# A change to a kernel

A Trainium2 kernel in Tile. Each change is traced through the code before it is run; then its result is given, and at the end why.

## The inputs

From the reference program:

~~~python
D_MODEL = 1024
BATCH = 1
SEQ = 1024
DEPTH = 2
DEC_BATCH = 8
DEC_SEQ = 16
PAST_LEN = 1024
CHUNK = 64
N_A = DEPTH // 2
N_B = DEPTH - N_A
N_MEM = 256
DA_HEADS = 4
DA_QK = 64
DA_V = 2 * DA_QK
DA_W = DA_HEADS * DA_V
SW_HEADS = 8
SW_KV = 2
SW_GROUP = SW_HEADS // SW_KV
SW_HD = 64
SW_W = SW_HEADS * SW_HD
WINDOW = 128
MEM_HEADS = 4
MEM_HD = 128
MEM_W = MEM_HEADS * MEM_HD
MIX_W = DA_W + MEM_W
A_SIZES = (DA_HEADS * 2 * DA_QK, DA_HEADS * 2 * DA_QK, DA_W, DA_W, MEM_W, MEM_W)
B_SIZES = (SW_W, SW_W, MEM_W, MEM_W)
ROPE_THETA = 500000.0
ROT_FRAC = 4
Q_BLOCK = 128
DN_ALPHA = (2 * DEPTH) ** 0.25
DN_BETA = (8 * DEPTH) ** -0.25
LN_EPS = 1e-5
NEG = -1e30
kernel_name = "yoco_diffattn_swa_sink_stream_step"
_drawn_inputs = setup_inputs
def setup_inputs(seed: int = 0) -> dict:
    key = jax.random.key(seed)
    ks = jax.random.split(key, 24)
    def nrm(k, shape, scale=1.0):
        return jax.random.normal(k, shape, jnp.float32) * scale
    wr = min(WINDOW, PAST_LEN)
    return {
        "x_prompt": nrm(ks[0], (BATCH, SEQ, D_MODEL)),
        "x_sample": nrm(ks[1], (DEC_BATCH, DEC_SEQ, D_MODEL)),
        "mem_prompt": nrm(ks[2], (BATCH, N_MEM, D_MODEL)),
        "cache_diff_k": nrm(ks[3], (N_A, DEC_BATCH, PAST_LEN, DA_HEADS, 2, DA_QK)),
        "cache_diff_v": nrm(ks[4], (N_A, DEC_BATCH, PAST_LEN, DA_HEADS, DA_V)),
        "cache_swa_k": nrm(ks[5], (DEC_BATCH, wr, SW_KV, SW_HD)),
        "cache_swa_v": nrm(ks[6], (DEC_BATCH, wr, SW_KV, SW_HD)),
        "cache_mem_k": nrm(ks[7], (DEPTH, DEC_BATCH, N_MEM, MEM_HEADS, MEM_HD)),
        "cache_mem_v": nrm(ks[8], (DEPTH, DEC_BATCH, N_MEM, MEM_HEADS, MEM_HD)),
        "w_in_a": nrm(ks[9], (N_A, D_MODEL, sum(A_SIZES)), D_MODEL ** -0.5),
        "lam_q1": nrm(ks[10], (N_A, DA_QK), 0.1),
        "lam_k1": nrm(ks[11], (N_A, DA_QK), 0.1),
        "lam_q2": nrm(ks[12], (N_A, DA_QK), 0.1),
        "lam_k2": nrm(ks[13], (N_A, DA_QK), 0.1),
        "diff_norm_g": 1.0 + nrm(ks[14], (N_A, DA_V), 0.02),
        "w_in_b": nrm(ks[15], (N_B, D_MODEL, sum(B_SIZES)), D_MODEL ** -0.5),
        "sinks": nrm(ks[16], (N_B, SW_HEADS), 0.5),
        "w_kv_shared": nrm(ks[17], (D_MODEL, 2 * SW_KV * SW_HD), D_MODEL ** -0.5),
        "w_mem_kv": nrm(ks[18], (DEPTH, D_MODEL, 2 * MEM_W), D_MODEL ** -0.5),
        "w_out": nrm(ks[19], (DEPTH, MIX_W, D_MODEL), MIX_W ** -0.5 * DN_BETA),
        "ln_g": 1.0 + nrm(ks[20], (DEPTH, D_MODEL), 0.02),
        "ln_b": nrm(ks[21], (DEPTH, D_MODEL), 0.02),
    }
def setup_inputs(seed=0):
    import zlib
    import numpy as np
    out = dict(_drawn_inputs(seed))
    spreads = {}
    factors = {'cache_mem_k': 3.276,
     'lam_q1': 200.0,
     'lam_k1': 2.707,
     'lam_q2': 54.448,
     'lam_k2': 8.695,
     'diff_norm_g': 95.085,
     'sinks': 64.0}
    for name, (base, spread) in spreads.items():
        noise = np.random.default_rng([zlib.crc32(name.encode()), seed]).standard_normal(out[name].shape)
        drawn = base * np.exp(spread * noise) if base else spread * noise
        out[name] = __import__('jax').numpy.asarray(drawn.astype(out[name].dtype))
    for name, factor in factors.items():
        out[name] = (out[name] * factor).astype(out[name].dtype)
    return out
~~~

## The kernel

This version passes the check below. Parts that the changes do not touch are left out, as marked.

~~~python
import collections
import math
import numpy as np
import concourse.bass as bass
import concourse.tile as tile
from concourse import mybir
from concourse._compat import with_exitstack
F32 = mybir.dt.float32
F32R = mybir.dt.float32r
AF = mybir.ActivationFunctionType
ALU = mybir.AluOpType
AX = mybir.AxisListType
PSUM = bass.MemoryType.PSUM
D = 1024
NK = 8
NT = 9
NPT = 8
DB = 8
NEG = -float(2.0 ** 100)
TOP = float(np.finfo(np.float32).max)
ALPHA = 4 ** 0.25
EPS = 1e-5
LAM_INIT = 0.8 - 0.6 * math.exp(-0.3 * 0)
MEM_SCALE = 128 ** -0.5
QK_SCALE = 0.125
LAG = 3
TIE = False
PROMPT = 4000
ORDER = [
[('gA', 0), ('kvA', 1), ('gA', 1), ('M', 0, 0), ('mq0', 1), ('M', 0, 1), ('mq0', 0), ('mq0', 2), ('mq0', 3), ('M', 1, 0), ('M', 1, 1), ('mg0', 0), ('mg0', 1), ('mg0', 2), ('mg0', 3)], [('gs', 0), ('gs', 1), ('mq1', 0), ('mq1', 1), ('mq1', 2), ('gs', 2), ('gs', 3), ('mg1', 0), ('mq1', 3), ('mg1', 3), ('mg1', 1), ('mg1', 2)]]
HEADS = [1, 2]
URGENT = 4000
RAWS = {"wraw": 3, "draw": 4, "ev": 2}
RATES = {('A', 0): (1.0, 3.5, 4), ('A', 1): (0.8, 1.76, 4), ('m', 0): (1.6, 3.25, 7), ('B', 0): (2.17, 2.16, 5), ('B', 1): (0.9, 3.0, 4), ('m', 1): (1.32, 2.18, 5)}
DECODE = 1.76
DECODE_FIRST = (8, 0, 1, 2, 3, 4, 5, 6, 7)
START = 0.8
POOLS = 5
BUILD = 2.53
class Side:
    def __init__(self, gen, done):
        self.gen, self.done, self.need, self.due = gen, done, None, 0.0
    def advance(self, n):
        self.due += n
        while self.due >= 1:
            self.due -= 1
            if self.need is None or self.need in self.done:
                self.need = next(self.gen, None)
    def flush(self):
        for _ in self.gen:
            pass
class Kernel:
    def __init__(self, ctx, tc, d):
        self.tc, self.nc, self.d = tc, tc.nc, d
        pool = lambda name, bufs, **kw: ctx.enter_context(tc.tile_pool(name=name, bufs=bufs, **kw))
        self.one = pool("one", 1)
        self.two = pool("two", 2)
        self.wpool = pool("wpool", 8)
        self.dram = pool("dram", 1, space=bass.MemoryType.DRAM)
        self.psum = pool("psum", 2, space=PSUM)
        self.uid, self.tiles = 0, {}
        self.fillers, self.done = collections.deque(), set()
        self.plan, self.loaded = [], {}
        self.recent, self.last = collections.deque(maxlen=LAG), None
        self.urgent = self.held = False
        self.rate = self.credit = 0.0
        self.turns = 0
        self.count, self.key, self.wz = 0, None, {}
    def nm(self, s):
        self.uid += 1
        return f"{s}_{self.uid}"
    def take(self, pool, shape, dt, tag, bufs):
        x = pool.tile(shape, dt, tag=tag, name=self.nm(tag), bufs=bufs)
        self.tiles[x.tensor.name] = tag, bufs, pool is self.psum
        return x
    def t1(self, shape, tag, dt=F32):
        return self.take(self.one, shape, dt, tag, 1)
    def t2(self, shape, tag, dt=F32, bufs=None):
        bufs = bufs or 2
        return self.take(self.two, shape, dt, tag, bufs)
    def ps(self, tag):
        bufs = {"pj": 2, "sc": 2, "tp": 2, "dc": 1, "do": 1}[tag]
        return self.take(self.psum, [128, 512], F32, tag, bufs)
    def split(self, hi, lo, src, eh="act", el="dve"):
        nc = self.nc
        if eh == "act":
            nc.scalar.copy(hi, src)
        else:
            nc.vector.tensor_copy(hi, src)
        (nc.vector if el == "dve" else nc.gpsimd).tensor_tensor(lo, src, hi, op=ALU.subtract)
    def load(self, tag, src):
        raw = self.t2([128, 512], tag, bufs=RAWS[tag])[:, :math.prod(src.shape[1:])]
        if len(src.shape) == 3:
            raw = raw.rearrange("p (a b) -> p a b", b=src.shape[2])
        self.nc.sync.dma_start(raw, src)
        return raw
    def load_split(self, hi, lo, tag, src, eh="act", el="dve"):
        self.split(hi, lo, self.load(tag, src), eh, el)
    def mm(self, *args, **kw):
        self.last = self.nc.tensor.matmul(*args, **kw).ins.name
    def tr(self, out, in_):
        k = in_.shape[0]
        self.last = self.nc.tensor.transpose(out, in_, self.ident[:k, :k]).ins.name
    def mm3(self, out, lh, ll, rh, rl, start=True, stop=True):
        self.mm(out, lh, rh, start=start, stop=False)
        self.mm(out, lh, rl, start=False, stop=False)
        self.mm(out, ll, rh, start=False, stop=stop)
    def background(self, name, gen):
        self.fillers.append((name, gen))
    def step(self):
        while self.fillers:
            if next(self.fillers[0][1], self) is not self:
                return True
            self.done.add(self.fillers.popleft()[0])
        return False
    def dose(self):
        if not self.urgent:
            self.recent.append(self.last)
        self.credit += DECODE if self.urgent else self.rate
        if not self.urgent and not self.held:
            self.steps()
    def steps(self):
        while self.credit >= 1:
            self.credit -= 1
            self.step()
    def first(self, gen, offset):
        while True:
            self.urgent = True
            with self.tc.high_priority(offset=offset):
                x = next(gen, self)
            self.urgent = False
            self.steps()
            if x is self:
                return
            yield x
    def need(self, name):
        while name not in self.done:
            self.step()
    def finish(self, *names):
        while self.fillers and not (names and all(x in self.done for x in names)):
            self.step()
    def fmm(self, *args, **kw):
        ins = self.nc.tensor.matmul(*args, **kw).ins
        if self.recent and TIE:
            order = mybir.DependencyInfo(mybir.DependencyClass.NoSync, mybir.DependencyReason.DATA)
            self.tc.add_manual_dep(ins, self.recent[0], order, reason="background")
    def phase(self, key):
        if self.key != key:
            self.key = key
            if key:
                self.rate, self.dec_rate, self.depth = RATES[key]
    def pipe(self, units, dec, builds):
        live, units = [], iter(units)
        while True:
            new = []
            if len(live) < self.depth:
                new = [f() for f in [next(units, None)] if f]
            if not live and not new:
                return
            self.count += len(new)
            self.held = True
            old, live = live, []
            for g in new + old:
                with self.tc.high_priority(offset=PROMPT):
                    on = next(g, self) is not self
                if on:
                    live.append(g)
                self.steps()
            self.held = False
            new = [g for g in live if g in new]
            live = live[len(new):] + live[:len(new)]
            dec.advance(self.dec_rate)
            builds.advance(BUILD)
    def since(self, n):
        while self.count < n:
            yield
    def side(self, gen):
        return Side(gen, self.done)
# ... lines 179 to 191 left out
    def setup(self):
# ... lines 193 to 230 left out
        self.mix = [[self.dram.tile([128, 512], F32, name=f"mix{l}_{t}") for t in range(NT)] for l in range(2)]
        self.q = [self.dram.tile([512, NT * 128], F32, name=f"q{l}") for l in range(2)]
        self.od = [self.dram.tile([128, 256], F32, name=f"od{p}") for p in range(2)]
        self.om = [self.dram.tile([128, 512], F32, name=f"om{l}") for l in range(2)]
        self.mixm = [[self.dram.tile([128, 4, 256], F32, name=f"mixm{l}_{pr}") for pr in range(4)] for l in range(2)]
        self.x1 = [self.dram.tile([128, 1024], F32, name=f"x1_{t}") for t in range(NT)]
        self.pre = {}
        kv = ((("kvA", 0), 256), (("kvA", 1), 256), (("kvB", 0), 128))
        self.kT = {k: self.dram.tile([n, NT * 128], F32, name=f"kT_{k[0]}_{k[1]}") for k, n in kv}
        self.v = {k: self.dram.tile([128, NT, n], F32, name=f"v_{k[0]}_{k[1]}") for k, n in kv}
    def load_x(self):
        self.TT = [self.t1([128, NK, NT * 128], x, F32R) for x in ("th", "tl")]
        self.T = [[x[:, :, t * 128:(t + 1) * 128] for x in self.TT] for t in range(NT)]
        for t in DECODE_FIRST:
            th, tl = self.T[t]
            for c in range(2):
                k = slice(4 * c, 4 * c + 4)
                raw = self.t2([128, 4, 128], "P0" if c else "kh", bufs=3 - c)
                self.nc.sync.dma_start(raw, self.d["xT"][t][:, k, :])
                self.split(th[:, k, :], tl[:, k, :], raw, "act", "dve")
    def weights(self, key, n=NK):
        while len(self.loaded.get(key, ((),))[0]) < n:
            self.preload(1)
        return self.loaded.pop(key)
    def planned(self, key, src):
        per = 512 // src.shape[2]
        self.plan += [(key, src[:, k:k + per, :]) for k in range(0, src.shape[1], per)]
    def preload(self, n, el="pool"):
        for key, src in self.plan[:n]:
            h, lo = (self.take(self.wpool, [128, 512], F32R, x, 8) for x in ("wh", "wl"))
            c = src.shape[2]
            view = lambda x: x.rearrange("p (a b) -> p a b", b=c)
            self.load_split(view(h), view(lo), "wraw", src, "act", el)
            w = self.loaded.setdefault(key, ([], []))
            for x, y in ((h, w[0]), (lo, w[1])):
                y += [x[:, j * c:(j + 1) * c] for j in range(src.shape[1])]
        del self.plan[:n]
    def product_T(self, w, tok):
        acc = self.ps("pj")[:, 0:384]
        for k in range(NK):
            self.fmm(acc, w[0][k], self.TT[0][:, k, tok], start=(k == 0), stop=False)
            self.fmm(acc, w[0][k], self.TT[1][:, k, tok], start=False, stop=False)
            self.fmm(acc, w[1][k], self.TT[0][:, k, tok], start=False, stop=(k == NK - 1))
            if k < NK - 1:
                yield
        return acc
# ... lines 277 to 321 left out
    def load_q(self, l, pair, t):
        self.need((("q", l), t // 3))
        x = self.t2([128, 256], "ldq").rearrange("p (a b) -> p a b", b=128)
        src = self.q[l][pair * 128:(pair + 1) * 128, t * 128:(t + 1) * 128].rearrange("(c d) t -> d c t", d=64)
        for i in range(2):
            self.nc.sync.dma_start(x[64 * i:64 * i + 64], src)
        qh, ql = self.q_tiles()
        self.split(qh, ql, x, "act", "pool")
        return [(qh[:, c], ql[:, c]) for c in range(2)]
    def load_q8(self, l, j):
        x = self.t2([128, 256], "ldq8", bufs=1).rearrange("p (a b) -> p a b", b=128)
        src = self.q[l][j * 256:(j + 1) * 256, NPT * 128:].rearrange("(h r) t -> r h t", r=128)
        self.nc.sync.dma_start(x, src)
        return x
    def reload_T(self, key, tag, tok, bufs=2, n=1):
        w = tok.stop - tok.start
        x = self.t2([128, 256], tag, bufs=bufs)[:, :n * w].rearrange("p (a b) -> p a b", b=w)
        for i in range(n):
            self.nc.sync.dma_start(x[:, i, :], self.pre[(*key[:-1], key[-1] + i), "T"][:, tok])
        return x
    def proj(self, t, w, n=512):
        th, tl = self.T[t]
        acc = self.ps("pj")
        mm = self.fmm
        for k in range(NK):
            mm(acc[:, :n], th[:, k, :], w[0][k], start=(k == 0), stop=False)
            mm(acc[:, :n], th[:, k, :], w[1][k], start=False, stop=False)
            mm(acc[:, :n], tl[:, k, :], w[0][k], start=False, stop=(k == NK - 1))
            if k < NK - 1:
                yield
        return acc
    def rope(self, x, t, n):
        nc = self.nc
        r = x[:, :, 0:16]
        tb = self.t2([128, n, 16], "ropeb", bufs=1)
        c = self.rc[:, t, :].unsqueeze(1).unsqueeze(1).broadcast_to([128, n, 2, 8])
        s0 = self.rs[:, t, 0:8].unsqueeze(1).broadcast_to([128, n, 8])
        s1 = self.rs[:, t, 8:16].unsqueeze(1).broadcast_to([128, n, 8])
        nc.gpsimd.tensor_tensor(tb[:, :, 0:8], x[:, :, 8:16], s0, op=ALU.mult)
        nc.gpsimd.tensor_tensor(tb[:, :, 8:16], x[:, :, 0:8], s1, op=ALU.mult)
        r4 = r.rearrange("p a (c b) -> p a c b", b=8)
        nc.gpsimd.tensor_tensor(r4, r4, c, op=ALU.mult)
        nc.gpsimd.tensor_tensor(r, r, tb, op=ALU.add)
    def gate(self, u, g):
        self.nc.scalar.activation(u, g, AF.Tanh, scale=0.5)
        self.nc.vector.scalar_tensor_tensor(u, u, 1.0, g, op0=ALU.add, op1=ALU.mult)
    def scratch(self, key, t, n):
        return self.pre.setdefault((key, t), self.dram.tile([128, n], F32, name=f"pre_{key[0]}_{key[1]}_{t}"))
    def load_k(self, key, rows, tok, x):
        w = tok.stop - tok.start
        for i in range(2):
            self.nc.sync.dma_start(x[64 * i:64 * i + 64, :w], self.kT[key][rows, tok])
        return x[:, :w]
    def load_v(self, key, t, n, cols, x):
        w = cols.stop - cols.start
        x = x[:, :n * w].rearrange("p (a b) -> p a b", b=w)
        self.nc.sync.dma_start(x, self.v[key][:, t:t + n, cols])
        return x
    def reload_cols(self, key, t, u):
        y = self.t2([128, 256], "ldu")[:, :u.stop - u.start]
        self.nc.sync.dma_start(y, self.pre[key, t][:, u])
        return y
    def evac(self, ev, acc, t, n):
        self.nc.scalar.copy(ev[:, :n * 64], acc[:, :n * 64])
        self.rope(ev[:, :n * 64].rearrange("p (a b) -> p a b", b=64), t, n)
        return n * 64
# ... lines 388 to 416 left out
    def load_k8(self, key, n):
        x = self.t2([128, 256], "ldq8", bufs=1)[:, :n * 128].rearrange("p (a b) -> p a b", b=128)
        self.nc.sync.dma_start(x, self.kT[key][:, NPT * 128:].rearrange("(h r) t -> r h t", r=128))
        return x
    def store_T(self, dst, src):
        n = src.shape[1]
        x = self.t2([128, 256], "mraw")[:, :n]
        self.nc.vector.transpose(x, src)
        for i in range(4):
            rows = slice(32 * i, 32 * i + 32)
            self.nc.sync.dma_start(dst.rearrange("(j c) t -> c j t", c=32)[:, :, rows], x[rows].rearrange("c (j r) -> c j r", r=32))
    def q_tiles(self):
        return [self.t2([128, 2, 128], x, F32R, bufs=2) for x in ("qh", "ql")]
    def stack_k(self, dst, x):
        self.nc.scalar.copy(dst, x)
        self.nc.gpsimd.tensor_tensor(dst[64:128], x[64:128], dst[64:128], op=ALU.subtract)
    def diff_prompt(self, p, h, t, built):
# ... lines 434 to 441 left out
        for c in range(2):
            nh = (n + 511) // 512
            scs = []
            m2 = self.t2([128, 2], "m2", bufs=3)
            for i in range(nh):
                kn = min(512, n - 512 * i)
# ... lines 448 to 452 left out
                if i == nh - 1:
                    nc.vector.memset(sc[0:64, kn - 64:kn], NEG)
                nc.vector.tensor_reduce(m2[:, i:i + 1], sc[:, :kn], axis=AX.X, op=ALU.max, negate=True)
                scs.append((sc, kn))
            nmx = m2[:, 0:1]
            if nh == 2:
                nc.vector.tensor_tensor(nmx, nmx, m2[:, 1:2], op=ALU.min)
            pt = self.t2([128, 1024], f"P{c}", bufs=2 - c)
            st = self.t2([128, 2], f"s{c}", bufs=2)
            for i, (sc, kn) in enumerate(scs):
                nc.scalar.activation(pt[:, 512 * i:512 * i + kn], sc[:, :kn], AF.Exp, bias=nmx, accum_out=st[:, i:i + 1])
            if nh == 2:
                nc.vector.tensor_tensor(st[:, 0:1], st[:, 0:1], st[:, 1:2], op=ALU.add)
            P.append(pt)
            s.append(st[:, 0:1])
        yield
        r1 = self.t2([128, 1], "r1", bufs=2)
# ... lines 470 to 474 left out
        A = P[0]
# ... lines 476 to 495 left out
    def split_T(self, blocks):
        n = len(blocks)
        tp = self.ps("tp").rearrange("p (a b) -> p a b", b=128)
        for j, x in enumerate(blocks):
            self.tr(tp[:, j, :], x)
        self.dose()
        ah = self.t2([128, 4, 128], "ah", F32R)
        al = self.t2([128, 4, 128], "al", F32R)
        self.split(ah[:, :n], al[:, :n], tp[:, :n], "act", "dve")
        return ah[:, :n], al[:, :n]
    def head_rms(self, out, o, gu, junk, x=""):
        nc = self.nc
        ss = self.t2([128, 2], "ss" + x, bufs=2)
        nc.vector.tensor_scalar(junk, o, -(2.0 ** 65), 2.0 ** 65, op0=ALU.max, op1=ALU.min)
        nc.scalar.activation(junk, junk, AF.Square, scale=2.0 ** -34, accum_out=ss[:, 0:1])
        rr = self.t2([128, 1], "rr" + x, bufs=2)
        nc.vector.tensor_scalar(rr, ss[:, 0:1], 2.0 ** 60, 2.0 ** 61, op0=ALU.min, op1=ALU.mult)
        nc.vector.tensor_scalar(rr, rr, EPS, None, op0=ALU.add)
        nc.gpsimd.tensor_tensor(rr, rr, self.nhalf[:, 0:1], op=ALU.pow)
        nc.vector.tensor_scalar(ss[:, 1:2], ss[:, 0:1], 2.0 ** 60, None, op0=ALU.is_lt)
        nc.vector.tensor_tensor(rr, rr, ss[:, 1:2], op=ALU.mult)
        nc.vector.scalar_tensor_tensor(out, o, rr, gu, op0=ALU.mult, op1=ALU.mult)
    def qbd_tile(self):
        x = self.t1([128, 512], "qbd", F32R)
        self.nc.gpsimd.memset(x.bitcast(F32), 0.0)
        return x
    def blocks(self, x, off, sb, sh):
        x = x[:, off:off + 16]
        return bass.AP(x.tensor, x.offset, [x.ap[0], [sb, 2], [sh, 2], [1, 16]])
    def add_parts(self, out, o, x, nm):
        self.nc.vector.tensor_tensor_reduce(out, o, x, -1.0, TOP, ALU.add, ALU.min, nm)
    def dk_tiles(self, n=512):
        return [self.t2([128, 512], x, F32R, bufs=4)[:, :n] for x in ("dkh", "dkl")]
    def p_tile(self, dt=F32):
        return self.t2([128, 512], "dP", dt, bufs=3)
    def raw_split(self, src, eh="act", el="dve"):
        h, lo = self.dk_tiles()
        self.turns += 1
        self.load_split(h, lo, "draw", src, eh, "pool" if self.turns % POOLS == 0 else el)
        return h, lo
    def diff_dec_units(self, p):
        c = {}
        return ([lambda bp=bp: self.diff_dec_s(p, bp, c) for bp in range(4)],
                [lambda bp=bp: self.diff_dec_v(p, bp, c) for bp in range(4)])
    def diff_dec_s(self, p, bp, c):
# ... lines 541 to 562 left out
        P = [None, None]
# ... lines 564 to 570 left out
        nc.vector.tensor_reduce(sn[:, 64:80], sn[:, 0:64].rearrange("p (x k) -> p k x", k=16), axis=AX.X, op=ALU.add)
        nc.vector.tensor_reduce(nm[:, 2:3], sn[:, 64:80], axis=AX.X, op=ALU.max, negate=True)
        nc.scalar.activation(Pn[:, 0:16], sn[:, 64:80], AF.Exp, bias=nm[:, 2:3], accum_out=st[:, 2:3])
        yield
# ... lines 575 to 600 left out
        for b in range(2):
            r = [slice(64 * b + 32 * i, 64 * b + 32 * i + 32) for i in range(2)]
            for i in range(2):
                x, w = P[i], nm[:, 4 + i:5 + i]
                at, of = r[i], r[1 - i]
                nc.scalar.activation(y[at], x[of], AF.Copy, scale=w[of])
                nc.vector.scalar_tensor_tensor(P[0][at], x[at], w[at], y[at], op0=ALU.mult, op1=ALU.add)
            w = nm[:, 6:7]
            nc.scalar.activation(z[r[0]], Pn[r[1], 0:16], AF.Copy, scale=w[r[1]])
# ... lines 610 to 613 left out
    def diff_dec_v(self, p, bp, c):
        nc = self.nc
        P = c[bp]
        at = self.ps("dc")
        av = at.rearrange("p (f j b x) -> p j b f x", f=2, b=2, x=32)
        for j in range(4):
            self.tr(av[:, j], P[:, j * 128:(j + 1) * 128])
        self.dose()
        aT = [self.p_tile(F32R).rearrange("p (a y x) -> p a y x", y=2, x=64) for _ in range(2)]
        for i, x in enumerate(aT):
            self.split(x[:, :, 0, :], x[:, :, 1, :], at[:, i * 256:(i + 1) * 256].rearrange("p (a x) -> p a x", x=64), "act", "dve")
        atn = self.ps("dc")
        self.tr(atn[0:48, 0:128], self.Pn)
# ... lines 627 to 658 left out
    def pick(self, dst, o, b0):
        ob = self.t2([128, 512], "ob", bufs=1)[0:64]
        self.nc.scalar.copy(ob, o[64:128])
        self.nc.vector.tensor_tensor(ob, o[0:64], ob, op=ALU.add)
        for x in range(4):
            b = b0 + x // 2
            src = ob[x * 16:x * 16 + 16, x * 128:(x + 1) * 128]
            self.nc.sync.dma_start(dst[b * 16:b * 16 + 16, (x % 2) * 128:(x % 2) * 128 + 128], src)
    def new_v(self, key, b0, nb, n):
        raw = self.t2([128, 512], "draw", bufs=RAWS["draw"])[0:16]
        src = self.v[key][:, NPT].rearrange("(b q) c -> q b c", q=16)[:, b0:b0 + nb, :]
        self.nc.sync.dma_start(raw[:, 0:nb * n].rearrange("q (b c) -> q b c", c=n), src)
        self.split(self.vn[0:16], self.vn[32:48], raw, "dve", "dve")
    def layer_a_kv(self, p):
        d = self.d
        rows = lambda t: slice(t * 128, (t + 1) * 128)
        cols = slice(p * 256, (p + 1) * 256)
        return self.project_kv(("kvA", p), 4,
                        lambda t, k: self.nc.sync.dma_start(d["kd"][rows(t), cols], k),
                        lambda t, v: self.nc.sync.dma_start(d["vd"][rows(t), cols], v), DECODE_FIRST)
    def kv_tile(self, tag, shape):
        return self.t2(shape, tag, F32R, bufs=3)
# ... lines 681 to 717 left out
    def project_mem(self, l, part):
        nc, d, out = self.nc, self.d, ("mk", "mv")[part]
        acc = [self.ps("pj") for _ in range(2)]
        for k in range(NK):
# ... lines 722 to 725 left out
            for j in range(2):
# ... lines 727 to 729 left out
                self.fmm(acc[j], ml, wh, start=False, stop=(k == NK - 1))
                if j == 0 or k < NK - 1:
                    yield
            self.preload(2)
# ... lines 734 to 739 left out
    def load_mem(self, name, l):
        x = self.t2([128, 1024], "P0")
        for i in range(2):
            self.nc.sync.dma_start(x[:, i * 512:i * 512 + 512], self.pre[(name, l), i])
        return x[:, 0:512], x[:, 512:1024]
    def build_mem(self, l, n0, n1):
        mk, mv = [], []
        def fill():
# ... lines 748 to 750 left out
            for i, raw in enumerate(self.load_mem("mk", l)):
                tp = self.ps("tp").rearrange("p (a b) -> p a b", b=128)
                for j in range(4):
                    self.tr(tp[:, j, :], raw[:, j * 128:(j + 1) * 128])
                at = lambda x: x[:, :, i * 128:(i + 1) * 128]
                self.split(at(mk[0]), at(mk[1]), tp)
                yield
            yield from self.since(n1)
# ... lines 759 to 763 left out
    def mem_prompt(self, l, h, pr, built):
# ... lines 765 to 772 left out
        yield
        while not mk:
            build.advance(1)
        sc = self.ps("sc")
# ... lines 777 to 779 left out
        nmx = self.t2([128, 4], "nmx4", bufs=2)[:, 0:2]
        nc.vector.tensor_reduce(nmx, sc[:, 0:512].rearrange("p (a b) -> p a b", b=256), axis=AX.X, op=ALU.max, negate=True)
        P = self.t2([128, 1024], "P0")
        s = self.t2([128, 4], "s4", bufs=2)[:, 0:2]
# ... lines 784 to 803 left out
    def mem_dec_units(self, l):
        c = {}
        ids = [(p, bq) for p in range(2) for bq in range(2)]
        return ([lambda p=p, bq=bq: self.mem_dec_s(l, p, bq, c) for p, bq in ids],
                [lambda p=p, bq=bq: self.mem_dec_v(l, p, bq, c) for p, bq in ids])
    def mem_dec_s(self, l, p, bq, c):
# ... lines 810 to 839 left out
        P = self.p_tile()
# ... lines 841 to 852 left out
    def mem_dec_v(self, l, p, bq, c):
        nc, d = self.nc, self.d
        P = c[p, bq]
# ... lines 856 to 872 left out
    def mem_units(self, l, built):
        pairs = range(4) if l else range(3, -1, -1)
        unit = lambda h, pr: lambda: self.mem_prompt(l, h, pr, built)
        turn = lambda pr: [lambda t=t: self.turn(l, t) for t in (2 * pr, 2 * pr + 1)] + [lambda: self.out_units(l, pr)]
        first = HEADS[l]
        units = [unit(h, pr) for h in range(first) for pr in pairs]
        last = [(pr, unit(h, pr)) for pr in pairs for h in range(first, 4)]
        n = 4 - first
        units += [u for _, u in last[:n]]
        for i, pr in enumerate(pairs):
            units += [u for _, u in last[n * i + n:n * i + n + 1]] + [lambda: iter([0, 0])] * (2 * (i == 3)) + turn(pr) + [u for _, u in last[n * i + n + 1:n * i + 2 * n]]
        return units
    def out_units(self, l, pr):
        for _ in range(3):
            yield
        for t in (2 * pr, 2 * pr + 1):
            self.background(("z", l, t), self.out_first(l, t))
# ... lines 890 to 908 left out
    def layer_end(self, l, dec):
        dec.flush()
        self.turn_new(l)
        self.background(("z", l, NPT), self.out_first(l, NPT))
        self.finish()
    def norm_stats(self, zz):
        nc = self.nc
        st = self.t2([128, 2, 6], "bn")
        for i in range(2):
            nc.vector.bn_stats(st[:, i, :], zz[i])
        mv = self.t2([128, 2], "bna")
        nc.vector.bn_aggr(mv, st)
        rr = self.t2([128, 1], "lnr")
        nc.vector.tensor_scalar(rr, mv[:, 1:2], EPS, None, op0=ALU.add)
        nc.gpsimd.tensor_tensor(rr, rr, self.nhalf[:, 0:1], op=ALU.pow)
        return mv, rr
# ... lines 925 to 944 left out
    def layer_b_kv(self):
        nc, d = self.nc, self.d
        def put(name):
            def f(t, x):
                if t >= 7:
                    nc.sync.dma_start(d[name][t - 7], x)
            return f
        return self.project_kv(("kvB", 0), 2, put("swk"), put("swv"), range(NT))
    def layer_b_build(self):
        K = [self.kv_tile("kh", [128, 1024]) for _ in range(2)]
        V = [self.kv_tile("vh", [128, 8, 128]) for _ in range(2)]
# ... lines 956 to 966 left out
    def layer_b(self, K, V, dec):
        self.phase(None)
        built = self.build_mem(1, 16, 19)
        units = [lambda j=j, t=t: self.swa_prompt(j, t, K, V) for j in range(2) for t in range(NPT)]
        self.count = 0
        self.pipe(units + self.mem_units(1, built), dec, built[2])
        self.layer_end(1, dec)
    def swa_prompt(self, j, t, K, V):
# ... lines 975 to 983 left out
        P = self.t2([128, 4, 256], "P0")
        s = self.t2([128, 4], "s4", bufs=2)
        for x2 in range(2):
# ... lines 987 to 996 left out
            xs = slice(2 * x2, 2 * x2 + 2)
            nc.vector.tensor_reduce(nmx[:, xs], sv[:, :, :n], axis=AX.X, op=ALU.max, negate=True)
            nc.vector.tensor_tensor(nmx[:, xs], nmx[:, xs], ns[:, xs], op=ALU.min)
            for xx in range(2):
# ... lines 1001 to 1015 left out
        for kv in range(2):
            for kb in range(nb):
                for i in range(2):
                    x = a[kb][i][:, 2 * kv:2 * kv + 2]
                    self.mm(o[:, kv], V[kv][:, k0 // 128 + kb], x, start=(kb + i == 0), stop=(kb == nb - 1 and i == 1))
            self.dose()
        yield
# ... lines 1023 to 1029 left out
    def swa_dec_units(self):
        c = {}
        return ([lambda b=b: self.swa_dec_s(b, c) for b in range(DB)], [lambda b=b: self.swa_dec_v(b, c) for b in range(DB)])
    def swa_dec_s(self, b, c):
# ... lines 1034 to 1066 left out
        nmx = self.t2([128, 1], "nmx", bufs=2)
        nc.vector.tensor_reduce(nmx, sc[:, 0:144], axis=AX.X, op=ALU.max, negate=True)
        nc.vector.tensor_tensor(nmx, nmx, self.nsinkr, op=ALU.min)
        P = c[b] = self.p_tile()
# ... lines 1071 to 1119 left out
    def to_T(self, t, *halves):
        th, tl = self.T[t]
        for c in range(2):
            tp = self.ps("tp").rearrange("p (a b) -> p a b", b=128)
            for j in range(4):
                self.tr(tp[:, j, :], halves[c][:, j * 128:(j + 1) * 128])
            self.split(th[:, 4 * c:4 * c + 4, :], tl[:, 4 * c:4 * c + 4, :], tp, "act", "dve")
    def x_rows(self, l, t, g):
        src = self.d["xn"][t] if l == 0 else self.x1[t]
        xr = self.t2([128, 512], "ev", bufs=RAWS["ev"])
        self.nc.sync.dma_start(xr, src[:, g * 512:(g + 1) * 512])
        return xr
    def out_first(self, l, t):
        if l not in self.wz:
            self.wz[l] = self.weights(("O", l, 0))
        if t == NPT:
            self.preload(8)
        acc = yield from self.proj(t, self.wz[l])
        xr = self.x_rows(l, t, 0)
        self.nc.vector.scalar_tensor_tensor(xr, xr, ALPHA, acc, op0=ALU.mult, op1=ALU.add)
        self.nc.sync.dma_start(self.scratch(("z", l), t, 512), xr)
        yield
# ... lines 1142 to 1168 left out
    def filler(self, *key):
        if key[0] == "M":
            return self.project_mem(*key[1:])
        if key[0] == "kvA":
            return self.layer_a_kv(key[1])
        if key[0] == "gA":
            return self.project_gate(key)
        if key[0] == "gs":
            return self.project_T(key, order=(0, 1, 2))
        return self.project_T(key, MEM_SCALE if key[0][1] == "q" else None)
    def run(self):
        d = self.d
        src = {("kvB", 0): d["wKV"]}
        for j in range(4):
            src["gs", j] = d["wBT"][j]
        for l in range(2):
            src["kvA", l], src["gA", l] = d["wA"][l], d["wGA"][l]
            for i in range(2):
                src["M", l, i], src["O", l, i] = d["wM"][l, i], d["wO"][l, i]
            for j in range(4):
                src["q", l, j] = d["wQT"][l, j]
                for i, x in enumerate("qg"):
                    src[f"m{x}{l}", j] = (d["wBT"][4:12] if l else d["wAT"])[2 * j + i]
        plan = []
        for l in range(2):
            plan += [("kvB", 0) if l else ("kvA", 0)] + [("q", l, j) for j in range(4)] + ORDER[l] + [("O", l, g) for g in range(2)]
        plan = [(key, src[key]) for key in plan]
        for key, src in plan:
            if key[0] == "M":
                for k in range(0, NK, 2):
                    self.planned(("MT", *key[1:], k), d["memT"][:, k:k + 2, :])
                    self.planned((*key, k), src[:, k:k + 2, :])
            else:
                self.planned(key, src)
        for k in range(NK):
            self.preload(1, ("pool", "dve")[k % 2])
        self.load_x()
        self.setup()
        self.background(("kvA", 0), self.layer_a_kv(0))
        self.background(("q", 0), self.project_q(0, (2, 0, 1)))
        for key in ORDER[0]:
            self.background(key, self.filler(*key))
        self.finish(("kvA", 0))
        units = [self.diff_dec_units(0), self.diff_dec_units(1), self.mem_dec_units(0)]
        dec = self.side(self.weave(*[[u for g in units for u in g[i]] for i in range(2)]))
        self.layer_a(dec)
        def store(dst, z):
            for c in range(2):
                cols = slice(c * 512, (c + 1) * 512)
                self.nc.sync.dma_start(dst[:, cols], z[:, cols])
        def turn(t, z):
            store(self.x1[t], z)
            self.to_T(t, z[:, 0:512], z[:, 512:1024])
        self.background(("O", 0, 1), self.out_second(0, turn))
        d = self.d
        self.nc.sync.dma_start(d["swko"], d["csk_n"][:, 16:128, :])
        self.nc.sync.dma_start(d["swvo"], d["csv_n"][:, 16:128, :])
        self.background(("kvB", 0), self.layer_b_kv())
        self.finish()
        self.background(("q", 1), self.project_q(1, (0, 1, 2)))
        for key in ORDER[1]:
            self.background(key, self.filler(*key))
        self.phase(("B", 0))
        self.credit, self.rate = 0.0, 8.0
        K, V = self.layer_b_build()
        self.need((("q", 1), 0))
        units = [self.swa_dec_units(), self.mem_dec_units(1)]
        dec = self.side(self.weave(*[[u for g in units for u in g[i]] for i in range(2)]))
        self.layer_b(K, V, dec)
        self.background(("O", 1, 1), self.out_second(1, lambda t, z: store(d["y"][t], z)))
        self.finish()
class Order:
    ENGINES = ("PE", "DVE", "Activation", "Pool", "SP")
    HANDOVER = {("Activation", "Pool"): 77, ("DVE", "Pool"): 79, ("PE", "Pool"): 68, ("Activation", "PE"): 54, ("DVE", "PE"): 55,
                ("Pool", "PE"): 54}
    LANDING, RATE, ISSUE, WAKE = 2000.0, 15.5, 460.0, 70.0
    STEP = {"DVE": (1.06, 145), "Activation": (0.83, 170), "Pool": (2.16, 190)}
    AHEAD = {"DVE": 80, "Activation": 100, "Pool": 45}
    def __init__(self, tc, tiles, ident):
        self.tc, self.tiles, self.ident = tc, tiles, ident
        self.ins = [i for i in tc.nc.all_instructions() if self.traced(i)]
        self.engine = [self.ENGINES.index(str(i.engine).split(".")[-1]) for i in self.ins]
        self.depend()
        self.cost()
        self.slots()
    def traced(self, i):
        return i.bass_priority is not None and i.outs and hasattr(list(i.outs)[0], "bass_ap")
    def regions(self, a):
        t, ap, off = a.bass_ap.tensor, [list(x) for x in a.bass_ap.ap], a.bass_ap.offset
        key = (t.name, off, str(ap))
        if key in self.seen:
            return self.seen[key]
        tag = self.tiles.get(t.name)
        parts, size = 1, math.prod(t.shape)
        if tag:
            size = math.prod(t.shape[1:])
            (step, n), ap = ap[0], ap[1:]
            p, off = divmod(off, size)
            last = p + (n - 1) * (step // size)
            parts = sum(1 << x for x in range(p // 16, last // 16 + 1))
        if tag and tag[2]:
            parts, mask = 255, 1
        else:
            grain = 1 if size <= 512 else 16
            dims = sorted((x for x in ap if x[1] > 1), reverse=True)
            run = 1
            while dims and dims[-1][0] == run:
                run *= dims.pop()[1]
            starts = [off]
            for s, n in dims:
                starts = [x + s * k for x in starts for k in range(n)]
            mask = 0
            for x in starts:
                lo, hi = x // grain, (x + run - 1) // grain
                mask |= ((1 << (hi - lo + 1)) - 1) << lo
        self.seen[key] = t.name, parts, mask
        return self.seen[key]
    def depend(self):
        self.seen, past = {}, collections.defaultdict(list)
        self.pred, self.uses = [], []
        for i, ins in enumerate(self.ins):
            pred, names = set(), set()
            ops = [(w, self.regions(a)) for w, x in ((0, ins.ins), (1, ins.outs)) for a in x if hasattr(a, "bass_ap")]
            for w, (name, p, m) in ops:
                names.add(name)
                pred.update(j for j, w2, p2, m2 in past[name] if j != i and (w or w2) and p & p2 and m & m2)
                past[name].append((i, w, p, m))
            for w, (name, p, m) in ops:
                if w:
                    past[name] = [x for x in past[name] if x[0] == i or x[2] & ~p or x[3] & ~m]
            self.pred.append(pred)
            self.uses.append([x for x in names if x in self.tiles])
        self.succ = [[] for _ in self.ins]
        for i, pred in enumerate(self.pred):
            for j in pred:
                self.succ[j].append(i)
    def cost(self):
        self.hold, self.time, self.move = [], [], []
        size = lambda a: math.prod(n for _, n in list(a.bass_ap.ap)[1:])
        for i, e in zip(self.ins, self.engine):
            ops = [a for a in (*i.ins, *i.outs) if hasattr(a, "bass_ap")]
            out, name, move = list(i.outs)[0], self.ENGINES[e], None
            n = max(size(a) for a in ops)
            if name == "PE":
                h = 108.0 if any(a.bass_ap.tensor.name == self.ident for a in ops) else max(108.0, size(out) / 2.25 + 2.5)
                t = h + 163
            elif name == "SP":
                h = t = self.ISSUE
                first = [next((n for _, n in a.bass_ap.ap if n != 1), 1) for a in (ops[0], out)]
                k = max(x for x in range(1, 17) if all(y % x == 0 for y in first))
                move = k, 4.0 * math.prod(n for _, n in out.bass_ap.ap) / k / self.RATE
            else:
                per, base = self.STEP[name]
                t = base + per * n
                if name == "Activation" and i.opcode == "Activation":
                    t += 150 if len(list(i.outs)) > 1 else 50
                if name == "Pool" and i.opcode != "TensorTensor":
                    t = 180 + 0.7 * n
                elif name == "Pool" and n == 1:
                    t = 557
                h = max(30, t - self.AHEAD[name])
            self.hold.append(h)
            self.time.append(t)
            self.move.append(move)
    def slots(self):
        self.left = collections.Counter(x for u in self.uses for x in u)
        self.first, self.place, self.bufs, count = {}, {}, {}, collections.Counter()
        for i, u in enumerate(self.uses):
            for x in u:
                if x not in self.first:
                    tag = self.tiles[x][0]
                    self.bufs[tag] = self.tiles[x][1]
                    self.first[x], self.place[x] = i, count[tag]
                    count[tag] += 1
    def schedule(self, rank):
        n, ne = len(self.ins), len(self.ENGINES)
        hand = [[self.HANDOVER.get((a, b), 36) for b in self.ENGINES] for a in self.ENGINES]
        free = {tag: [0.0] * b for tag, b in self.bufs.items()}
        given, have, left, until = collections.Counter(), set(), dict(self.left), collections.defaultdict(float)
        wait, at, clock = [len(p) for p in self.pred], [0.0] * n, [0.0] * ne
        rings, slow = [0.0] * 16, 0.0
        ready, seq = [set() for _ in range(ne)], [[] for _ in range(ne)]
        for i in range(n):
            if not wait[i]:
                ready[self.engine[i]].add(i)
        def slot(i):
            t = 0.0
            for x in self.uses[i]:
                if x not in have:
                    tag = self.tiles[x][0]
                    if self.first[x] != i or self.place[x] != given[tag] or not free[tag]:
                        return None
                    t = max(t, min(free[tag]))
            return t
        for _ in range(n):
            best = None
            for e in range(ne):
                for i in ready[e]:
                    t = max(clock[e], at[i])
                    if best and (t, e) > best[:2]:
                        continue
                    s = slot(i)
                    if s is not None:
                        x = (max(t, s), e, rank[i], i)
                        if best is None or x < best:
                            best = x
            start, e, _, i = best
            ready[e].discard(i)
            seq[e].append(i)
            h, t = self.hold[i], start + self.time[i]
            if e == 0:
                gap = start - clock[e]
                if gap > 60:
                    h += 106 if h > 110 else 50
                if gap > 2500:
                    slow = start + 3400
                if start < slow:
                    h *= 1.85
            elif self.move[i]:
                k, d = self.move[i]
                for r in sorted(range(16), key=lambda r: rings[r])[:k]:
                    rings[r] = max(start + h, rings[r]) + d
                    t = max(t, rings[r] + self.LANDING)
            else:
                if start > clock[e] + 1:
                    h += self.WAKE
                t += self.WAKE
            clock[e] = start + h
            for x in self.uses[i]:
                tag = self.tiles[x][0]
                if x not in have:
                    have.add(x)
                    given[tag] += 1
                    free[tag].remove(min(free[tag]))
                until[x] = max(until[x], t + 50)
                left[x] -= 1
                if not left[x]:
                    free[tag].append(until[x])
            for j in self.succ[i]:
                b = self.engine[j]
                same = start + self.hold[i] if e == 0 else t if self.move[i] else t - (30 if e == 3 else 60)
                at[j] = max(at[j], same if b == e else t if self.move[i] else t + hand[e][b])
                wait[j] -= 1
                if not wait[j]:
                    ready[b].add(j)
        return seq
    def keep(self):
        edge = mybir.DependencyInfo(mybir.DependencyClass.NoSync, mybir.DependencyReason.DATA)
        for seq in self.schedule([i.bass_priority for i in self.ins]):
            for a, b in zip(seq, seq[1:]):
                self.tc.add_manual_dep(self.ins[b], self.ins[a].name, edge, reason="order")
@with_exitstack
def stream_step(ctx, tc, d):
    k = Kernel(ctx, tc, d)
    k.run()
    Order(tc, k.tiles, k.ident.tensor.name).keep()
def _rope_tables(pos):
    inv = np.float32(500000.0) ** (-np.arange(8, dtype=np.float32) / np.float32(8))
    ang = pos.astype(np.float32)[:, None] * inv[None, :].astype(np.float32)
    return np.cos(ang), np.sin(ang)
def _layout(i):
    f = lambda a: np.ascontiguousarray(a)
    o = {}
    xp, xs = i["x_prompt"][0], i["x_sample"].reshape(128, D)
    xn = np.concatenate([xp, xs]).reshape(NT, 128, D)
    o["xn"] = xn
    o["xT"] = xn.reshape(NT, 128, NK, 128).transpose(0, 3, 2, 1)
    o["memT"] = i["mem_prompt"][0].reshape(256, NK, 128).transpose(2, 1, 0)
    def wlay(w):
        return w.reshape(NK, 128, -1).transpose(1, 0, 2)
    wa = i["w_in_a"][0]
    q, k, v, gd, mq, gm = (wa[:, j * 512:(j + 1) * 512] for j in range(6))
    halves = [slice(p * 256, (p + 1) * 256) for p in range(2)]
    o["wA"] = np.stack([wlay(np.concatenate([k[:, c], v[:, c]], 1)) for c in halves])
    o["wGA"] = np.stack([wlay(gd[:, c]) for c in halves])
    def qT(a):
        a = a.reshape(D, 8, 64)
        rot = a[:, :, :16].reshape(D, 8, 2, 8).transpose(0, 2, 1, 3)
        return np.stack([wlay(x.reshape(D, 128)) for x in (rot, *(a[:, :, 16 * j:16 * j + 16] for j in range(1, 4)))])
    qa = q
    chunks = lambda a: [wlay(a[:, c * 128:(c + 1) * 128]) for c in range(a.shape[1] // 128)]
    pairs = lambda a, b: [x for ab in zip(chunks(a), chunks(b)) for x in ab]
    o["wAT"] = np.stack(pairs(mq, gm))
    wb = i["w_in_b"][0]
    q, s, mq, gm = (wb[:, j * 512:(j + 1) * 512] for j in range(4))
    perm = lambda a: a.reshape(D, 2, 4, 64).transpose(0, 2, 1, 3).reshape(D, 512)
    q, s = perm(q), perm(s)
    o["wBT"] = np.stack(chunks(s) + pairs(mq, gm))
    o["wQT"] = np.stack([qT(qa), qT(q)])
    o["wKV"] = wlay(i["w_kv_shared"])
    o["wM"] = np.stack([np.stack([wlay(i["w_mem_kv"][l][:, j * 512:(j + 1) * 512]) for j in range(2)]) for l in range(2)])
    wo = i["w_out"].copy()
    wo[1, :512] = wo[1, :512].reshape(2, 4, 64, D).transpose(1, 0, 2, 3).reshape(512, D)
    o["wO"] = np.stack([np.stack([wlay(wo[l][:, j * 512:(j + 1) * 512]) for j in range(2)]) for l in range(2)])
    dk = i["cache_diff_k"][0].reshape(4, 2, 2, 512, 2, 2, 128)
    o["dk"] = dk.transpose(4, 0, 2, 6, 1, 5, 3).reshape(2, 4, 2, 128, 2048)
    dv = i["cache_diff_v"][0].reshape(4, 2, 8, 128, 2, 2, 128)
# ... lines 1466 to 1481 left out
    pos = np.concatenate([np.arange(1024), 1024 + np.tile(np.arange(16), 8)]).reshape(NT, 128)
# ... lines 1483 to 1495 left out
_OUTS = {
# ... lines 1497 to 1499 left out
def kernel(**inputs):
# ... lines 1501 to 1505 left out
    for n, a in arrays.items():
        d[n] = nc.dram_tensor(n, a.shape, mybir.dt.from_np(a.dtype), kind="ExternalInput").ap()
    for n, s in _OUTS.items():
        d[n] = nc.dram_tensor(n, s, F32, kind="ExternalOutput").ap()
# ... lines 1510 to 1527 left out
~~~

## The check

Each version is built for the chip and then run in the instruction-level simulator with its race detector on. The run must end, and the outputs must be finite and agree with the reference within bounds. A version can fail by a data race, a semaphore race, a deadlock, NaN or inf, wrong values, a read of memory that it has not written, or a refusal by the build. The simulator fills memory that was never written with NaN and refuses most reads of bytes that still belong to an earlier tile. Tile gives a tile its slot at its first write; tiles of one tag take their slots in the order in which the code first writes them, while other ready work may be reordered; a deadlock over slots is found when the kernel is built. The race detector takes semaphore waits and drains, with what follows from them, as order. Queue order serves between TensorE's matmuls and transposes, except in the row-tile case below; on another engine it does not order a compute instruction's write after an earlier compute instruction's read, whatever the distance. It also counts as data races, when nothing orders them, two engines on one PSUM bank and 32-partition quadrant, reads included; two matmuls from different row tiles of one tiling mode into one bank and quadrant; and two Pool instructions in which different Q7 cores both read or both write the same 16 partitions, the cores being counted from each operand's start partition. A wait on an engine's compute instruction covers its earlier compute instructions. Most reads of SBUF or PSUM bytes last written under another tensor's name are refused, padding included.

## Change 1, to the kernel above

~~~diff
--- before.py
+++ after.py
@@ -1241,7 +1241,7 @@
     ENGINES = ("PE", "DVE", "Activation", "Pool", "SP")
     HANDOVER = {("Activation", "Pool"): 77, ("DVE", "Pool"): 79, ("PE", "Pool"): 68, ("Activation", "PE"): 54, ("DVE", "PE"): 55,
                 ("Pool", "PE"): 54}
-    LANDING, RATE, ISSUE, WAKE = 2000.0, 15.5, 460.0, 70.0
+    LANDING, RATE, ISSUE, WAKE = 1600.0, 17.0, 460.0, 45.0
     STEP = {"DVE": (1.06, 145), "Activation": (0.83, 170), "Pool": (2.16, 190)}
     AHEAD = {"DVE": 80, "Activation": 100, "Pool": 45}
     def __init__(self, tc, tiles, ident):
@@ -1291,7 +1291,9 @@
             ops = [(w, self.regions(a)) for w, x in ((0, ins.ins), (1, ins.outs)) for a in x if hasattr(a, "bass_ap")]
             for w, (name, p, m) in ops:
                 names.add(name)
-                pred.update(j for j, w2, p2, m2 in past[name] if j != i and (w or w2) and p & p2 and m & m2)
+                bank = name in self.tiles and self.tiles[name][2]
+                pred.update(j for j, w2, p2, m2 in past[name] if j != i and p & p2 and m & m2
+                            and (w or w2 or bank and self.engine[j] != self.engine[i]))
                 past[name].append((i, w, p, m))
             for w, (name, p, m) in ops:
                 if w:
@@ -1303,7 +1305,7 @@
             for j in pred:
                 self.succ[j].append(i)
     def cost(self):
-        self.hold, self.time, self.move = [], [], []
+        self.hold, self.time, self.move, self.port = [], [], [], []
         size = lambda a: math.prod(n for _, n in list(a.bass_ap.ap)[1:])
         for i, e in zip(self.ins, self.engine):
             ops = [a for a in (*i.ins, *i.outs) if hasattr(a, "bass_ap")]
@@ -1327,6 +1329,16 @@
                 elif name == "Pool" and n == 1:
                     t = 557
                 h = max(30, t - self.AHEAD[name])
+            port = 0
+            if name == "Pool":
+                port = 3 if i.opcode == "TensorTensor" and n >= 16 else 2
+            elif name == "DVE" and not any(self.tiles.get(a.bass_ap.tensor.name, (0, 0, 0))[2] for a in ops):
+                wide = sum(size(a) > 1 for a in ops[:-1])
+                if i.opcode == "TensorTensor" or i.opcode == "TensorScalarPtr" and (wide > 1 or len(ops) > 3 or n >= 64):
+                    port = 1
+                elif i.opcode == "TensorCopy" and n >= 64:
+                    port = 1
+            self.port.append(port)
             self.hold.append(h)
             self.time.append(t)
             self.move.append(move)
@@ -1346,7 +1358,7 @@
         free = {tag: [0.0] * b for tag, b in self.bufs.items()}
         given, have, left, until = collections.Counter(), set(), dict(self.left), collections.defaultdict(float)
         wait, at, clock = [len(p) for p in self.pred], [0.0] * n, [0.0] * ne
-        rings, slow = [0.0] * 16, 0.0
+        rings, slow, held = [0.0] * 16, 0.0, [0.0] * 4
         ready, seq = [set() for _ in range(ne)], [[] for _ in range(ne)]
         for i in range(n):
             if not wait[i]:
@@ -1364,7 +1376,7 @@
             best = None
             for e in range(ne):
                 for i in ready[e]:
-                    t = max(clock[e], at[i])
+                    t = max(clock[e], at[i], held[self.port[i]])
                     if best and (t, e) > best[:2]:
                         continue
                     s = slot(i)
@@ -1394,6 +1406,10 @@
                     h += self.WAKE
                 t += self.WAKE
             clock[e] = start + h
+            if self.port[i] == 1:
+                held[2] = held[3] = max(held[2], start + h)
+            elif self.port[i] == 3:
+                held[1] = max(held[1], start + h)
             for x in self.uses[i]:
                 tag = self.tiles[x][0]
                 if x not in have:
~~~

### Trace

1. The diff, hunk by hunk. All hunks lie in class `Order`.
- Hunk 1: `LANDING`, `RATE`, `WAKE` become 1600.0, 17.0, 45.0. They feed `move`, `t` and `h`.
- Hunk 2: `depend` gains `bank` and adds predecessors between two reads of one PSUM tile (tags `pj`, `sc`, `tp`, `dc`, `do`) on different engines.
- Hunk 3: `cost` creates the list `self.port`.
- Hunk 4: `cost` gives each instruction a `port` of 0 to 3.
- Hunk 5: `schedule` creates `held = [0.0] * 4`.
- Hunk 6: the candidate time includes `held[self.port[i]]`.
- Hunk 7: `held[1]`, `held[2]`, `held[3]` are updated after each pick.
- No engine instruction, operand, shape, tile or `bufs` count is added or removed. What reaches the build is the set of edges from `keep`.

2. What `Order` hands to Tile. `keep` runs `for a, b in zip(seq, seq[1:])` and calls `add_manual_dep(self.ins[b], self.ins[a].name, edge, ...)` with `DependencyClass.NoSync`. Each edge joins two neighbours on one engine. No semaphore is written or removed by these lines; Tile still tracks RAW, WAR and WAW from tile access history, serializes same-bank pairs of two engines within a tensor, and emits the waits. The change can therefore fail by a Python error, by a cycle among edges, dependencies and slots, or by a pair that only the old order kept apart.

3. Hunk 1. Can a constant break the arithmetic? `move = k, 4.0 * prod / k / self.RATE` divides by 17.0. For a `[128, 512]` load, k = 16 and d = 4 × 65536 / 16 / 17 ≈ 964, against 1057 before. `t = max(t, rings[r] + self.LANDING)` stays positive. Only the ranking by time moves.

4. Hunk 2, names and precedence. `self.engine` is assigned in `__init__` before `self.depend()`. `self.tiles[name]` is `(tag, bufs, pool is self.psum)`, so index 2 is a bool; `name in self.tiles and` guards DRAM tensors. `w or w2 or bank and X` parses as `w or w2 or (bank and X)`, so every old predecessor is kept.

5. Hunk 2, run on `split_T`. Four transposes write `tp`; `regions` gives each PSUM operand `parts, mask = 255, 1`, so each write prunes the earlier entries and `past` holds the last transpose, index a. `nc.scalar.copy(hi, src)` at a+1 gets {a}. The DVE `tensor_tensor(lo, src, hi)` reads `tp`: old rule {a}, new rule also a+1, which it already had through `hi`. In `pick`, the DVE add likewise already follows the ScalarE copy through `ob`. In `diff_dec_v`, `at` is read by ACT, DVE, ACT, DVE over `i = 0, 1`. The second ACT copy now follows the first DVE subtract, which is a new edge. Can such edges form a cycle inside the model? `past[name]` holds only indices j appended earlier, and `j != i` excludes the instruction itself, so every edge points backward in trace order and the graph is acyclic.

6. Does hunk 2 agree with what Tile enforces? The Trainium skill, "PSUM — Partial Sum Buffer", states that two engines on one bank and quadrant collide even when both read. Tile serializes such pairs from its access history, in trace order. Under the old model the ACT order could place an instruction without knowing that edge. Under the new one the simulated sequence is a linear extension that contains it, since all 128 partitions and the whole tile count as one region. The model now covers more of Tile's edges, which narrows the room for a cycle.

7. Hunk 4, run by hand.
- A matmul or DMA: `port = 0`; `held[0]` is never written.
- Pool `tensor_tensor` in `rope`, n = 4 × 8 = 32: port 3. The `pow` with n = 1: port 2.
- DVE `tensor_scalar` on SBUF: `ops[:-1]` drops the last output; `size(a)` is the lambda defined above; `ops` is non-empty because `traced` requires an output with `bass_ap`.
- DVE with a PSUM operand: `self.tiles.get(name, (0, 0, 0))[2]` is true, port 0.
- `i.opcode` is already compared with strings in this function. On DVE, a string that matches nothing leaves port 0.
The block sits at loop level, beside `self.hold.append(h)`, so `self.port` has one entry per instruction, each within the four entries of `held`.

8. Hunks 5 to 7. Can `held` leave `best` as None? `held` only raises t by a finite number. The `continue` needs `best` to be set, and `slot(i)` does not read `held`. After a port-1 pick at start 1000 with h = 300, `held[2] = held[3] = 1300`; a ready Pool instruction is ranked at 1300 and remains a candidate. This models the exclusive shared port that the Trainium skill, "SBUF — State Buffer", describes, and is a timing estimate only.

9. Can the new timing strand the model on slots, so that `start, e, _, i = best` raises? `slot` grants a tile only when `self.first[x] == i`, `self.place[x] == given[tag]` and a slot is free. Take the lowest unscheduled trace index i. Its predecessors are lower, hence scheduled. Tiles of its tag with an earlier place were first touched at lower indices, hence given. None with a later place can be given before it. Example with `tp`, bufs 2: tile 2 needs tile 0 or 1 fully used; tile 3 cannot take that slot first. A slot is lacking only if `bufs` earlier tiles all have uses later in trace than i. Whether those later uses can run depends on `pred`, `place` and `bufs`, and not on time: a grant forced in place order never disables another instruction's grant except through per-tag counts that are fixed. Of these inputs only `pred` changed, by read-read edges on PSUM that Tile itself imposes (step 6). A block through such an edge would be a block in the real dependency graph under any order.

10. Can Tile deadlock on the new sequences? The model emits one global order in which each instruction follows its predecessors and takes slots in the order the code first writes them, the rule Tile follows. The chains from `keep` are projections of that order. A remaining gap is any dependency Tile draws that `depend` does not, for example where its tracking is coarser than the 16-partition, 1- or 16-element masks; it may also add waits for DVE instructions whose inputs start in different quadrants. On one engine a reversed pair with such a missing dependency would close a cycle with a `NoSync` edge. The printed lines show no DVE instruction whose inputs start in different quadrants: `y[at]`, `x[at]`, `w[at]` share a start partition, and the cross-partition moves are ScalarE copies. Much of the decode code is left out.

11. Can a new order expose a race? Data pairs keep Tile's semaphores. The exception is two TensorE instructions, which get queue order only; that is enough except for two matmuls from different row tiles of one tiling mode into one bank and quadrant. All accesses to one PSUM tile overlap in `regions`, so writes to a tile stay chained in trace order under both versions, and two live tiles never share a bank. The accumulation groups of `mm3` and `proj` keep their `start`/`stop` order by the same chain, so the values are unchanged. The score matmuls in `diff_prompt` and the decode functions are left out.

12. Weighing. No certain fault was found. The possible ones, in order: a build-time deadlock from a dependency the model lacks, then a race that depended on the old order. The riskiest effect is the reordered DVE and Pool chain in `keep`; it is closed by `pred.update(...)`, which keeps every old edge and adds PSUM read pairs, and by `self.place[x] != given[tag]`, which fixes slot order. The version should build, run and match the reference.

Verdict before the run: it passes the check (chance of passing: 86 in 100).

### Result

The version passed the check.

## Why change 1 passed

A near version deadlocked:

~~~text
DeadlockException: Deadlock detected!
  line 1524, in kernel: with tile.TileContext(nc, schedule_with_timeline_sim=True) as tc:
~~~

From that version to this one:

~~~diff
--- before.py
+++ after.py
@@ -1292,5 +1292,7 @@
             for w, (name, p, m) in ops:
                 names.add(name)
-                pred.update(j for j, w2, p2, m2 in past[name] if j != i and (w or w2) and p & p2 and m & m2)
+                bank = name in self.tiles and self.tiles[name][2]
+                pred.update(j for j, w2, p2, m2 in past[name] if j != i and p & p2 and m & m2
+                            and (w or w2 or bank and self.engine[j] != self.engine[i]))
                 past[name].append((i, w, p, m))
             for w, (name, p, m) in ops:
~~~

The fragile place is `keep`, which turns each simulated per-engine sequence into `NoSync` edges. Those chains are sure to be free of cycles only if `depend` knows every ordering Tile adds by itself. The rule: two engines on one PSUM bank and quadrant collide even when both only read (the Trainium skill, "PSUM — Partial Sum Buffer"), so Tile serializes such pairs within a tensor.

The near version differs only in `pred.update(...)` and the `bank` line that feeds it. With `(w or w2)` alone, two reads of a PSUM tile on different engines had no edge in the model. The schedule could then pick them against Tile's order, and the chains closed a cycle: `DeadlockException: Deadlock detected!` at `with tile.TileContext(nc, schedule_with_timeline_sim=True) as tc:`. The message names no pair; a likely one is `at` in `diff_dec_v`, where the second ScalarE copy shares only `at` with the first VectorE subtract. A deadlock found at build yields no program.

The term `bank and self.engine[j] != self.engine[i]` adds that edge, and `parts, mask = 255, 1` makes the whole tile one region. The kernel before the change had the same `(w or w2)` line; it was likely protected only by its old timing, which happened to pick those pairs in Tile's order. The pass settles nothing about the chip (not run).

The trace in hindsight. The forecast was right. Steps 5 and 6 decided it: they found the new read-read edge on `at` in `diff_dec_v` and matched it to the order Tile imposes. One clause of step 10 is too wide: not every printed cross-partition move is a ScalarE copy, since the VectorE subtract in `new_v` writes `self.vn[32:48]` from `raw` and `self.vn[0:16]`; both inputs start at partition 0, so the step's conclusion stands. The figures recount: 16384 / 17 ≈ 964, 16384 / 15.5 ≈ 1057, and n = 32 for the first `rope` multiply. Step 6 undersold the line as one that "narrows the room for a cycle"; the near version shows that the new timing deadlocks without it. Steps 10 and 11 rested on left-out decode and score code, and step 6 assumed that Tile serializes in trace order. The pass settles, for this schedule in the simulator, the doubts on a missing dependency (step 10) and on a race (step 11).

To carry over. When a change retimes a hand-written scheduler whose per-engine order is pinned with `add_manual_dep`, check that its dependency model contains the orderings Tile adds itself, reads of one PSUM tile by two engines included; a missing edge can stay hidden under the old timing and become a build deadlock under the new.
